# A change to a kernel

A Trainium2 kernel in raw Bass. Each change is traced through the code before it is run; then its result is given, and at the end why.

## The inputs

From the reference program:

~~~python
D_MODEL = 1024
BATCH = 1
SEQ = 256
DEPTH = 2
GRID_W = 64
HEAD_DIM = 128
ATTN_WIDTH = D_MODEL
N_HEADS = ATTN_WIDTH // HEAD_DIM
N_KV_HEADS = 2
GROUP = N_HEADS // N_KV_HEADS
KV_WIDTH = N_KV_HEADS * HEAD_DIM
Q_BLOCK = 128
ROPE_THETA = 10000.0
ROPE_HALF = HEAD_DIM // 2
POOL_WINDOWS = (2, 4, 8, 16)
N_POOL_GROUPS = 4
POOL_WIDTH = D_MODEL // 2
POOL_GROUP_DIM = POOL_WIDTH // N_POOL_GROUPS
IN_COLS = ATTN_WIDTH + 2 * KV_WIDTH + POOL_WIDTH + 2 * D_MODEL
N_PEER_HEADS = 8
PEER_QUERY_DIM = 512
SUBKEY_DIM = PEER_QUERY_DIM // 2
N_KEYS = 128
N_EXPERTS = N_KEYS * N_KEYS
PEER_TOPK = 16
TOKEN_BLOCK = 128
N_ADA = 6
EPS = 1e-6
DEPTH_2 = 4
N_MIXERS = 3
HEAD_DIM_2 = 64
ROT_DIM = HEAD_DIM_2 // 4
ROPE_THETA_2 = 500000.0
NORM_EPS = 1e-6
D_FF = 4 * D_MODEL
DIFF_HEADS = D_MODEL // (2 * HEAD_DIM_2)
DIFF_QK_WIDTH = DIFF_HEADS * 2 * HEAD_DIM_2
DIFF_V_DIM = 2 * HEAD_DIM_2
DIFF_IN = 2 * DIFF_QK_WIDTH + DIFF_HEADS * DIFF_V_DIM
DENSE_Q_BLOCK = 128
MOBA_TOPK = 3
def setup_inputs(seed=0):
    out = dict(first_inputs(seed))
    for name, value in second_inputs(seed + 1).items():
        if name != "x":
            out[name + "_2"] = value
    return out
def setup_inputs(seed=0):
    import zlib
    import numpy as np
    out = dict(_drawn_inputs(seed))
    spreads = {}
    factors = {'q_norm_w': 8.0,
     'k_norm_w': 8.0,
     'pool_scale': 2.972,
     'mlp_norm_g_2': 3.204,
     'diff_lam_q2_2': 4.059,
     'diff_subln_g_2': 3.852,
     'swa_b_in_2': 25.668,
     'swa_sinks_2': 18.377,
     'final_norm_g_2': 7.86}
    for name, (base, spread) in spreads.items():
        noise = np.random.default_rng([zlib.crc32(name.encode()), seed]).standard_normal(out[name].shape)
        drawn = base * np.exp(spread * noise) if base else spread * noise
        out[name] = __import__('jax').numpy.asarray(drawn.astype(out[name].dtype))
    for name, factor in factors.items():
        out[name] = (out[name] * factor).astype(out[name].dtype)
    return out
~~~

## The kernel

This version passes the check below. Parts that the changes do not touch are left out, as marked.

~~~python
from contextlib import ExitStack
import concourse.bass as bass
import numpy as np
from concourse import mybir
F32 = mybir.dt.float32
F32R = mybir.dt.float32r
I32 = mybir.dt.int32
U32 = mybir.dt.uint32
ALU = mybir.AluOpType
ACT = mybir.ActivationFunctionType
AX = mybir.AxisListType.X
P = 128
D = 1024
S = 256
NT = S // P
KC = D // P
UC = 512
RING = 4
RING2 = 2
NPC = 4
# ... lines 21 to 24 left out
NQ1, NKV1 = 8, 2
NPG = 4
PH = 8
NKEY = 128
# ... lines 29 to 37 stand in the diff
D_FF = 4096
SWA_IN = 1280
# ... lines 40 to 51 stand in the diff
        lo, hi = COFF[name]
        t[:, lo:hi] = a.reshape(P, hi - lo)
    put("ident", np.eye(P, dtype=np.float32))
    tok = np.arange(S)
    inv1 = (1.0 / (np.float32(10000.0) ** (np.arange(0, 64, 2, dtype=np.float32) / np.float32(64)))).astype(np.float32)
    ang = np.stack([(tok // 64).astype(np.float32)[:, None] * inv1,
# ... lines 58 to 66 left out
    for w in POOL_WINDOWS:
        lo = np.clip(tok - w // 2, 0, S)
        hi = np.clip(tok + w // 2, 0, S)
        m = ((k >= lo[:, None]) & (k < hi[:, None])) / (hi - lo)[:, None].astype(np.float64) - np.eye(S)
        pools.append(m.T.reshape(NT, P, S))
# ... lines 72 to 77 stand in the diff
        self.nsub, self.join, self.width, self.vcol = nsub, join, width, vcol
        self.kshare, self.vshare, self.nblk, self.scale, self.mask = kshare, vshare, nblk, scale, mask
        self.nout = nsub // join
    def score_operands(self, s):
# ... lines 82 to 102 left out
    def __init__(self, ring=RING):
        self.ring = ring
        self.unit = 0
        self.lin = 0
# ... lines 107 to 122 left out
UNIT_AT = {u: (i % RING, 16 * (i // RING + 1)) for i, u in enumerate(FIRST_UNITS)}
# ... lines 124 to 130 left out
def program(nc, T, out):
    with ExitStack() as ctx:
        def sb(name, shape, dt=F32):
            return ctx.enter_context(nc.sbuf_tensor(name, shape, dt))
# ... lines 135 to 141 stand in the diff
        ident = cst("ident")
        x = sb("x_res", [P, NT, D])
        xn = sb("xn", [P, NT, D])
        xT_at = nc.sbuf_base
        xT = sb("xT", [P, KC, S])
        tokb = sb("tokb", [P, NT, D])
# ... lines 148 to 150 left out
        ring = sb("ring", [P, RING, KC, UC])
        vbuf_at = nc.sbuf_base
        vbuf = sb("vbuf", [P, GB, D])
        rowb = sb("rowb", [P, 2, D])
        prow = sb("prow", [P, P])
# ... lines 156 to 162 left out
        pr = sb("pr", [P, 2, NT, S])
        pT = sb("pT", [P, 2, NT, S])
# ... lines 165 to 175 left out
        posfl = sb("posfl", [P, 4, TOPK])
        base_f = sb("base_f", [P, 1])
# ... lines 178 to 180 left out
        eidx = sb("eidx", [P, 4, TOPK], U32)
# ... lines 182 to 185 left out
        actw = sb("actw", [P, 4, TOPK])
        lin = ctx.enter_context(nc.psum_tensor("lin", [P, 4, 512], F32))
        psT = ctx.enter_context(nc.psum_tensor("psT", [P, 2, 512], F32))
        psS = ctx.enter_context(nc.psum_tensor("psS", [P, 2, 512], F32))
        ubuf = proj[:, :, :].rearrange("p t (b d) -> p (t b) d", d=D)
        poolw = vbuf[:, 0:4, :]
        qkT = vbuf[:, 4:8, :].rearrange("p b (h s) -> p (b h) s", s=S)
        mT = pT[:, :, :, :].rearrange("p a b s -> p (a b) s")
        mixT = pr[:, :, :, :].rearrange("p a b s -> p (a b) s")
        qTx = sm[:, :, :, :].rearrange("p a b s -> p (a b) s")
# ... lines 196 to 202 stand in the diff
        sc2 = xn[:, :, :].rearrange("p t (b n) -> p (t b) n", n=256)
        bias_row = vbuf[:, 0:2, :].rearrange("p a d -> p (a d)")
        def split_tensor(name, shape, at):
            return nc.alloc_sbuf_tensor_at(name, shape, F32R, offset=at)
        ws = split_tensor("weights_split", [P, NPC, 2, D], ring_at + 2 * 4 * KC * UC)
        xh = split_tensor("xT_high", [P, KC, S], xT_at)
        xl = split_tensor("xT_low", [P, KC, S], vbuf_at + 2 * 4 * D)
# ... lines 210 to 219 left out
        s_const = sem("const_loaded")
# ... lines 221 to 232 left out
        p_tr = sem("params_transposed")
# ... lines 234 to 255 left out
        sk_used = sem("sub_keys_copied")
        q_done = sem("peer_query_done")
        q_used = sem("peer_query_copied")
        ps_done = sem("peer_scores_done")
# ... lines 260 to 273 stand in the diff
        lo_ready = sem("piece_low_ready")
        pc_used = sem("piece_used")
        xh_ready = sem("xT_high_ready")
# ... lines 277 to 282 left out
        dchain = sem("dve_step")
        achain = sem("act_step")
# ... lines 285 to 288 left out
        waits_met = sem("waits_met")
        cleared = [ld, sk_ld, [s_par, s_poolw, x_ready, n_sq, n_rec, n_rstd,
                   xn_ready, tr_done, tr_used, lin_done, lin_used, p_tr, p_col, s_cact, s_ada,
# ... lines 292 to 299 stand in the diff
                eng.sem_inc(waits_met, 1)
        def layer_end(eng, l):
            eng.sem_inc(arrive, 1)
            wait_loop(eng, go, l + 1)
# ... lines 304 to 310 stand in the diff
                n = C.unit
                slot, _ = C.next_slot()
                if n >= RING:
                    sp.wait_ge(*used[n - RING])
                used.append(used_up)
                dst = ring[:, slot, :, :].rearrange("p k n -> p (k n)")[:, 0:kc * cols]
# ... lines 317 to 319 left out
            with sp.Fori(0, DEPTH) as l:
                C = Counts()
                used.clear()
                sp.dma_start(prow[0:48, :], T["ada_b"][l].rearrange("(r j) -> r j", j=P)).then_inc(s_par, 16)
                sp.dma_start(prow[48:56, :], T["norm_mix_w"][l].rearrange("(r j) -> r j", j=P)).then_inc(s_par, 16)
                sp.dma_start(prow[56:64, :], T["norm_ffn_w"][l].rearrange("(r j) -> r j", j=P)).then_inc(s_par, 16)
                sp.dma_start(prow[64:72, :], T["c"].rearrange("a (r j) -> (a r) j", j=P)).then_inc(s_par, 16)
                sp.dma_start(prow[72:76, :], T["pool_scale"][l].rearrange("(r j) -> r j", j=P)).then_inc(s_par, 16)
                sp.dma_start(wrow[:, 0, :], T["q_norm_w"][l].rearrange("(a d) -> a d", a=1).to_broadcast([P, HD1])).then_inc(s_par, 16)
                sp.dma_start(wrow[:, 1, :], T["k_norm_w"][l].rearrange("(a d) -> a d", a=1).to_broadcast([P, HD1])).then_inc(s_par, 16)
                sp.dma_start(mixw[:, :, :], T["pool_mix_w"][l].rearrange("g c d -> c g d")).then_inc(s_par, 16)
                for g in range(2):
                    lo = (3 * g + 2) * D
                    sp.dma_start(rowb[:, g, :], T["ada_b"][l][lo:lo + D].rearrange("(a d) -> a d", a=1).to_broadcast([P, D])).then_inc(s_par, 16)
# ... lines 334 to 338 left out
                sp.dma_start(poolw, T["w_pool_o"][l].rearrange("(k p) n -> p k n", p=P)).then_inc(s_poolw, 16)
# ... lines 340 to 343 left out
                def head_loads(h, j, first):
# ... lines 345 to 348 left out
                    sp.dma_start(ring[:, j, :, :], cols_of(T["w_query"][l], h * UC, UC)
                                 if isinstance(h, int) else
                                 T["w_query"][l].rearrange("(k p) (h n) -> h p k n", p=P, n=UC)[h]).then_inc(ld[j], 16)
                    if first:
                        sp.wait_ge(lin_done, 13)
# ... lines 354 to 359 stand in the diff
                    for j in range(2):
                        head_loads(2 * hp + j, j, False)
                sp.wait_ge(x_ready, 2)
                wait_loop(sp, arrive, 4 * l + 4, alone=True)
# ... lines 364 to 366 left out
                sp.sem_inc(go, 1)
            C = Counts(RING2)
            sp.dma_start(rowb[:, 0, :], T["final_norm_w"].rearrange("(a d) -> a d", a=1).to_broadcast([P, D])).then_inc(s_par, 16)
            sp.dma_start(rowb[:, 1, :], T["final_norm_g_2"].rearrange("(a d) -> a d", a=1).to_broadcast([P, D])).then_inc(s_par, 16)
            sp.dma_start(prow[0:32, :], T["attn_norm_g_2"].rearrange("l (r j) -> (l r) j", j=P)).then_inc(s_par, 16)
            sp.dma_start(prow[32:64, :], T["mlp_norm_g_2"].rearrange("l (r j) -> (l r) j", j=P)).then_inc(s_par, 16)
            sp.dma_start(posi[:, :], T["positions_2"].rearrange("a (t p) -> p (a t)", p=P)).then_inc(s_par, 16)
            sp.dma_start(wrow[:, 0:2, :], T["diff_subln_g_2"].rearrange("(a l) d -> a l d", a=1).to_broadcast([P, 2, P])).then_inc(s_par, 16)
            sp.dma_start(sinks[:, :], T["swa_sinks_2"].to_broadcast([P, 16])).then_inc(s_par, 16)
            sp.dma_start(bias_row[:, 0:SWA_IN], T["swa_b_in_2"].to_broadcast([P, SWA_IN])).then_inc(s_par, 16)
            for i, m in enumerate(MIXERS2):
                slot = i // 3
                if m is DIFF:
                    if slot:
                        sp.wait_ge(lam_x, 1)
                    for v, name in enumerate(("q1", "k1", "q2", "k2")):
                        sp.dma_start(lamv[:, v, :], T[f"diff_lam_{name}_2"][slot:slot + 1, :].to_broadcast([P, HD2])).then_inc(lam_e, 16)
# ... lines 384 to 415 left out
        def _(pe):
            def tr_group(C, srcs):
                if C.tr >= 2:
                    pe.wait_ge(tr_used, C.tr - 1)
                for n, src in enumerate(srcs):
                    mm = pe.transpose(psT[:, C.tr % 2, n * P:(n + 1) * P], src, ident)
# ... lines 422 to 431 left out
            def linear(C, lhs, kc, rhs, cols):
# ... lines 433 to 435 left out
                for t in range(NT):
                    for k in range(kc):
                        mm = pe.matmul(lin[:, pair + t, 0:cols], lhs[:, k, t * P:(t + 1) * P], rhs[:, k, :],
# ... lines 439 to 441 left out
            def linear_units(C, lhs, n, cols=UC):
                for _ in range(n):
                    slot, landed = C.next_slot()
# ... lines 445 to 447 left out
            def attention(C, m):
# ... lines 449 to 462 left out
                for i in range(m.nsub + 4):
                    if i < m.nsub:
# ... lines 465 to 468 left out
                        for t in range(NT):
                            n = m.keys(t)
                            mm = pe.matmul(psS[:, g % 2, t * S:t * S + n], qkT[lo:hi, qb, t * P:(t + 1) * P],
# ... lines 472 to 474 left out
                    if o is not None:
# ... lines 476 to 479 left out
                        for n, (kt, t) in enumerate(m.blocks()):
                            mm = pe.transpose(psT[:, g % 2, n * P:(n + 1) * P],
# ... lines 482 to 488 left out
            def values(C, m, o):
# ... lines 490 to 495 left out
                for t in range(NT):
                    mine = [(n, kt) for n, (kt, tt) in enumerate(m.blocks()) if tt == t]
                    for n, kt in mine:
                        mm = pe.matmul(lin[:, g % 2, t * m.width:(t + 1) * m.width],
# ... lines 500 to 502 left out
            def ada_sum(n):
                pe.wait_ge(acc_ready, n + 1)
                acc = ada_acc[:, n % 2, :]
                row = {4: psS[:, 1, :], 5: psT[:, 1, :], 10: lin[:, 2, :], 11: lin[:, 3, :]}
                if n in row:
                    mm = pe.matmul(row[n], ones, acc, start=True, stop=True)
                else:
                    for j in range(4):
                        mm = pe.matmul(psS[:, 0, 4 * n + j:4 * n + j + 1], acc[:, j * P:(j + 1) * P], ones[:, 0:1],
# ... lines 512 to 514 left out
            with pe.Fori(0, DEPTH) as l:
# ... lines 516 to 525 left out
                for n in range(8):
                    slot, landed = UNIT_AT["in", n]
                    pe.wait_ge(ld[slot], landed)
# ... lines 529 to 535 left out
                for g in range(NPG):
                    for kt in range(NT):
                        lo = COFF["pool"][0] + (g * NT + kt) * S
                        mm = pe.matmul(psS[:, g // 2, (g % 2) * S:(g % 2 + 1) * S],
                                       proj[:, kt, 1536 + g * P:1536 + (g + 1) * P], const[:, lo:lo + S],
                                       start=(kt == 0), stop=(kt == NT - 1))
                mm.then_inc(pl_mm, 1)
                ada_sum(10)
                pe.wait_ge(pl_cp, 1)
                for g in range(NPG):
                    mm = pe.matmul(psS[:, g // 2, (g % 2) * S:(g % 2 + 1) * S], mixw[:, g, :], mT[:, g, :],
                                   start=True, stop=True)
                mm.then_inc(pl_mm, 1)
# ... lines 549 to 552 left out
                for n in range(2):
                    slot, landed = C.next_slot()
                    pe.wait_ge(ld[slot], landed)
# ... lines 556 to 563 left out
                for n in range(2):
                    slot, landed = C.next_slot()
                    pe.wait_ge(ld[slot], landed)
# ... lines 567 to 570 left out
                def query(h, j, first):
                    wait_loop(pe, sk_ld[j], 16 if isinstance(h, int) and h < 2 else (h - j) * 8 + 16)
                    if not (isinstance(h, int) and h == 0):
                        wait_loop(pe, ps_used, h)
                        wait_loop(pe, q_used, h)
# ... lines 576 to 592 stand in the diff
                                mm = pe.matmul(psS[:, 1, (2 * t + q) * NKEY:(2 * t + q + 1) * NKEY],
# ... lines 594 to 608 stand in the diff
                    for k in range(0, KC, 4):
                        tr_group(C, [xT[:, k + b, t * P:(t + 1) * P] for b in range(4)])
                pe.wait_ge(tr_used, C.tr)
# ... lines 612 to 618 stand in the diff
                        expert_sum(2 * hp, 0, t)
                    query(2 * hp + 2, 0, False)
                    for t in range(NT):
                        expert_sum(2 * hp + 1, 1, t)
# ... lines 623 to 629 stand in the diff
                C.lin += 2
                layer_end(pe, l)
            C = Counts(RING2)
            pe.wait_ge(s_par, 128)
            pe.transpose(psT[:, 0, 0:64], prow[0:64, :], ident[0:64, 0:64]).then_inc(p_tr, 1)
# ... lines 635 to 639 left out
            def linear2(cols):
# ... lines 641 to 643 left out
                for p in range(NPC):
                    pe.wait_ge(lo_ready, NPC * C.unit + p + 1)
                    for t in range(NT):
                        for kk in range(2):
# ... lines 648 to 650 left out
                            mm = three(lin[:, pair + t, 0:cols], (xh[:, k, tok], xl[:, k, tok]), w,
                                       k == 0, k == KC - 1)
                    mm.then_inc(pc_used, 1)
                C.next_slot()
                C.lin += 1
            for i, m in enumerate(MIXERS2):
# ... lines 657 to 676 left out
                def up(n, b, q0):
                    if not (isinstance(n, int) and n + ub < 2):
                        wait_loop(pe, rl_done, n + (ub - 1))
                    for p in range(NPC):
                        wait_loop(pe, lo_ready, q0 + (p + 1))
                        for k in range(KC):
                            w = [ws[:, p, q, k * P:(k + 1) * P] for q in range(2)]
                            mm = three((psT, psS)[b][:, p // 2, (p % 2) * S:(p % 2 + 1) * S], w,
                                       (xh[:, k, :], xl[:, k, :]), k == 0, k == KC - 1)
                        mm.then_inc(pc_used, 1)
                def down(n, b, q0, last=False):
                    wait_loop(pe, a_done, n + (ub + 1))
                    for p in range(NPC):
                        wait_loop(pe, lo_ready, q0 + (p + 1))
                        for t in range(NT):
                            a = [a_s[:, b, q, p * S + t * P:p * S + (t + 1) * P] for q in range(2)]
                            for half in range(2):
                                w = [ws[:, p, q, half * 512:(half + 1) * 512] for q in range(2)]
                                mm = three(lin[:, 2 * half + t, :], a, w, False, last and p == NPC - 1)
# ... lines 696 to 709 left out
        def _(act):
            chain = [0]
            def link(ins):
                chain[0] += 1
                ins.then_inc(achain, 1)
                act.wait_ge(achain, chain[0])
# ... lines 716 to 764 left out
            act.wait_ge(s_const, 32)
            with act.Fori(0, DEPTH) as l:
# ... lines 767 to 784 left out
                act.activation(mT.rearrange("p a s -> p (a s)"), psS[:, :, :].rearrange("p b n -> p (b n)"), ACT.Copy).then_inc(pl_cp, 1)
                act.wait_ge(pl_mm, 2)
                act.wait_ge(pt_done, C.out)
                for g in range(NPG):
                    a = act.activation(mixT[:, g, :], psS[:, g // 2, (g % 2) * S:(g % 2 + 1) * S], ACT.Copy, scale=pcol[:, 72 + g:73 + g])
                a.then_inc(pl_cp, 1)
                C.x += 1
                act.wait_ge(tr_used, 4 + 5 + 4)
                norm(C)
                def query_copies(h):
# ... lines 795 to 801 stand in the diff
                    cb = NT * j + t
                    c = (h - j) * 2 + cb
                    wait_loop(act, idx_ready, c + 1)
                    act.activation(eg[:, cb, :], tops[:, cb, :], ACT.Exp, bias=nmx[:, cb, :],
# ... lines 806 to 816 stand in the diff
                    for t in range(NT):
                        expert_weights(2 * hp, 0, t)
                    query_copies(2 * hp + 2)
                    for t in range(NT):
                        expert_weights(2 * hp + 1, 1, t)
                query_copies(PH - 1)
# ... lines 823 to 831 left out
            def high_at(slot, landed, q0, kind, w, first=False):
                wait_loop(act, ld[slot], landed)
                for p in range(NPC):
                    if not first:
                        wait_loop(act, pc_used, q0 + (p + 1 - NPC))
                    act.activation(part(p, 0, kind, w), raw_piece(slot, p, kind, w), ACT.Copy).then_inc(hi_ready, 1)
            def high(kind="flat", w=D):
                q0 = NPC * C.unit
                slot, landed = C.next_slot()
                high_at(slot, landed, q0, kind, w, first=(q0 == 0))
            def xT_high(C, gains):
                for k in range(0, KC, 2):
# ... lines 844 to 846 left out
                    else:
                        for b in range(2):
                            a = act.activation(xh[:, k + b, :], psT[:, C.tr % 2, b * S:(b + 1) * S], ACT.Copy,
                                               scale=gains[:, k + b:k + b + 1])
                    a.then_inc(xh_ready, 1)
                    C.tr += 1
            for i, m in enumerate(MIXERS2):
# ... lines 854 to 860 left out
                for n in range(1, n_in + 1):
                    if n < n_in:
                        high(w=w_in)
                    if m is not SWA:
                        act.wait_ge(pc_used, NPC * (C.unit - (n < n_in)))
                        pair = 2 * (C.lin % 2)
                        act.activation(proj[:, :, (n - 1) * UC:n * UC], lin[:, pair:pair + 2, :], ACT.Copy).then_inc(lin_used, 1)
# ... lines 868 to 896 left out
                with act.Fori(0, 3) as r:
                    for b in range(2):
                        n = 2 * r + (b + 1)
                        landed = 32 * r + 16 * b
# ... lines 901 to 915 left out
        def _(dve):
            chain = [0]
            def link(ins):
                chain[0] += 1
                ins.then_inc(dchain, 1)
                dve.wait_ge(dchain, chain[0])
# ... lines 922 to 1089 left out
            def ada_unit(n):
                slot, landed = UNIT_AT["ada", n]
# ... lines 1092 to 1108 left out
            def gate_row(a, half, src):
                dve.wait_ge(s_ada, 6 * a + 5 + half)
                row = rowb[:, a, half * UC:(half + 1) * UC]
# ... lines 1112 to 1115 left out
            with dve.Fori(0, DEPTH) as l:
# ... lines 1117 to 1159 left out
                dve.sem_inc(qk_ready, 1)
# ... lines 1161 to 1164 left out
                dve.sem_inc(tok_ready, 1)
# ... lines 1166 to 1170 left out
                for n in range(4):
# ... lines 1172 to 1178 left out
                    dve.sem_inc(lin_used, 1)
                    C.lin += 1
                link(dve.tensor_tensor(xn[:, :, :], xn[:, :, :], tokb[:, :, :], ALU.add))
                dve.sem_inc(merged_ready, 1)
# ... lines 1183 to 1186 left out
                dve.sem_inc(u_free, GB)
# ... lines 1188 to 1193 left out
                def topk(h, j, t):
                    cb = NT * j + t
                    restart_chain()
                    if t == 0:
                        wait_loop(dve, ps_done, h + 1)
                        link(dve.tensor_copy(topb[:, :, 0, :], psS[:, 1, :].rearrange("p (a n) -> p a n", n=NKEY)))
                        dve.sem_inc(ps_used, 1)
# ... lines 1201 to 1203 left out
                    grid = [P, TOPK, TOPK]
                    def down(a):
                        return a.rearrange("p (a b) -> p a b", b=1).to_broadcast(grid)
                    def along(a):
                        return a.rearrange("p (a b) -> p a b", a=1).to_broadcast(grid)
                    def m(q):
# ... lines 1210 to 1216 stand in the diff
                    link(dve.tensor_scalar(posu[:, 2, :], posu[:, 0, :], 15, None, ALU.bitwise_and))
                    link(dve.tensor_copy(posfl[:, 0:2, :], posu[:, 1:3, :]))
                    for q in range(2):
                        link(dve.tensor_tensor(m(2 + q), down(posfl[:, q, :]), along(cst("iota")), ALU.is_equal))
                        link(dve.tensor_tensor(m(4 + q), m(2 + q), along(idxf[:, q, :]), ALU.mult))
# ... lines 1222 to 1230 stand in the diff
                        n = 16 * cb + k
                        wait_loop(dve, u_ld[n % GB], l * LANDED + (h - j) * 64 + 16 * (n // GB + 1))
                        dve.tensor_tensor_reduce(ubuf[:, n % GB, :], ubuf[:, n % GB, :], tokb[:, t, :], 1.0, 0.0,
                                                 ALU.mult, ALU.add, hdot[:, cb, k:k + 1]).then_inc(h_ready, 1)
                    wait_loop(dve, gate_ready, c + 1, alone=True)
                    restart_chain()
                    link(dve.reciprocal(ers[:, cb, 1:2], ers[:, cb, 0:1]))
# ... lines 1238 to 1249 stand in the diff
                            dots(2 * hp + j, j, t)
                            topk(2 * hp + j + 1, 1 - j, t)
                for t in range(NT):
# ... lines 1253 to 1259 stand in the diff
                layer_end(dve, l)
            def rope2(h0, nh):
                for t in range(NT):
                    v = proj[:, t, h0 * HD2:(h0 + nh) * HD2].rearrange("p (h d) -> p h d", d=HD2)
                    x1, x2 = v[:, :, 0:8], v[:, :, 8:16]
                    co = cs2[:, 0, t, :].rearrange("p (a f) -> p a f", a=1).to_broadcast([P, nh, 8])
# ... lines 1266 to 1276 left out
            dve.wait_ge(p_tr, 1)
            dve.tensor_copy(pcol[:, 0:64], psT[:, 0, 0:64]).then_inc(p_col, 1)
            link(dve.tensor_copy(posf[:, :], posi[:, :]))
            for t in range(NT):
                ins = dve.tensor_scalar(ang[:, 0, t, :], cst("inv"), posf[:, t:t + 1], None, ALU.mult)
# ... lines 1282 to 1298 left out
            dve.sem_inc(rope_arg, 1)
            norm(C, (rowb[:, 0, :], x))
            dve.sem_inc(x_ready, 1)
# ... lines 1302 to 1304 left out
            for i, m in enumerate(MIXERS2):
# ... lines 1306 to 1354 left out
                if m is DIFF:
# ... lines 1356 to 1358 left out
                    dve.sem_inc(hn_sq, 1)
# ... lines 1360 to 1366 left out
                dve.sem_inc(tok_ready, 1)
# ... lines 1368 to 1374 left out
                def square(n, b):
                    wait_loop(dve, rl_done, n + (ub + 1))
                    dve.tensor_tensor(rl(b), rl(b), rl(b), ALU.mult).then_inc(sq_done, 1)
                def act_low(n, b):
                    wait_loop(dve, ahi_done, n + (ub + 1))
                    dve.tensor_tensor(a_s[:, b, 1, :], rl(b), a_s[:, b, 0, :].bitcast(F32), ALU.subtract).then_inc(a_done, 1)
# ... lines 1381 to 1401 left out
            norm(C, (rowb[:, 1, :], xn))
            dve.sem_inc(xn_ready, 2)
        @block.gpsimd
# ... lines 1405 to 1434 stand in the diff
    from concourse.bass_utils import run_bass_kernel_spmd as _run
    nc = _bacc.Bacc("TRN2", target_bir_lowering=False, num_devices=1)
    arrays, tensors = {}, {}
    for name in INS1 + INS2:
        a = np.ascontiguousarray(inputs[name])
        arrays[f"in_{name}"] = a
        tensors[name] = nc.dram_tensor(f"in_{name}", a.shape, mybir.dt.from_np(a.dtype), kind="ExternalInput").ap()
    arrays["in_consts"] = const_table()
    tensors["consts"] = nc.dram_tensor("in_consts", (P, CW), F32, kind="ExternalInput").ap()
# ... lines 1444 to 1447 left out
~~~

## The check

Each version is built for the chip and then run in the instruction-level simulator with its race detector on. The run must end, and the outputs must be finite and agree with the reference within bounds. A version can fail by a data race, a semaphore race, a deadlock, NaN or inf, wrong values, a read of memory that it has not written, or a refusal by the build. The simulator fills memory that was never written with NaN and refuses most reads of bytes that still belong to an earlier tile.

## Change 1, to the kernel above

~~~diff
--- before.py
+++ after.py
@@ -29,9 +29,10 @@
 NEXP = NKEY * NKEY
 TOPK = 16
 GB = 8
-DB = 4
-V0 = GB + 2 * NT * TOPK
+NSET = 4
+SETROWS = TOPK // NSET
 LANDED = 16 * PH * NT * TOPK // GB
+VLANDED = 16 * SETROWS * PH * NT
 DEPTH2 = 4
 HD2 = 64
 ROT = 16
@@ -40,12 +41,14 @@
 NSWA = 4
 POOL_WINDOWS = (2, 4, 8, 16)
 CONSTS = [("ident", 128), ("cos", 128), ("sin", 128), ("zero", 512), ("causal", 512),
-          ("band", 512), ("pool", 2048), ("inv", 8), ("iota", 16)]
+          ("band", 512), ("pool", 2048), ("inv", 8), ("iota", 16),
+          ("m32", 128), ("g16", 16), ("m8", 128)]
 COFF = {}
 CW = 0
 for _n, _w in CONSTS:
     COFF[_n] = (CW, CW + _w)
     CW += _w
+CRES = COFF["m8"][0]
 def const_table():
     t = np.zeros((P, CW), np.float32)
     def put(name, a):
@@ -72,6 +75,10 @@
     put("pool", np.stack(pools).astype(np.float32).transpose(2, 0, 1, 3))
     put("inv", np.broadcast_to((np.float32(500000.0) ** (-np.arange(0, ROT, 2, dtype=np.float32) / np.float32(ROT))).astype(np.float32), (P, 8)))
     put("iota", np.broadcast_to(np.arange(16, dtype=np.float32), (P, 16)))
+    row = np.arange(P)
+    put("m8", (row[:, None, None] % 8 == np.arange(8)[None, :, None]) & np.ones((1, 1, 16), bool))
+    put("g16", row[:, None] // 8 == np.arange(16)[None, :])
+    put("m32", np.arange(32)[None, None, :] == 8 * np.arange(4)[None, :, None] + row[:, None, None] // 16)
     return t
 class Mixer:
     def __init__(self, nsub, join, width, vcol, kshare, vshare, nblk, scale, mask):
@@ -135,7 +142,7 @@
         def sem(name):
             return ctx.enter_context(nc.semaphore(name))
         ctx.enter_context(nc.allow_non_contiguous_dma(reason="small parameter vectors"))
-        const = sb("const", [P, CW])
+        const = sb("const", [P, CRES])
         def cst(name):
             lo, hi = COFF[name]
             return const[:, lo:hi]
@@ -196,7 +203,25 @@
         skT = pT[:, 0, :, :].rearrange("p a (b k) -> p (a b) k", k=NKEY)
         topb = rope_t[:, :, :].rearrange("p a (b n) -> p a b n", b=2)
         skn = ring[:, 2, 0:2, :].rearrange("p j (q d) -> p j q d", q=2)
-        diag = ring[:, 3, 0, :].rearrange("p (b n) -> p b n", b=DB)
+        m8 = prow
+        wst = rowb[:, 0, :].rearrange("p (b g c) -> p b g c", b=2, g=TOPK)
+        small = pT[:, 1, :, :].rearrange("p a s -> p (a s)")
+        rep_i = small[:, 0:2 * P].rearrange("p (b n) -> p b n", b=2)
+        rep_w = small[:, 2 * P:3 * P]
+        eidxT = small[:, 3 * P:3 * P + 4 * TOPK].bitcast(U32).rearrange("p (b n) -> p b n", b=4)
+        ring3 = ring[:, 3, :, :].rearrange("p k n -> p (k n)")
+        ring2 = ring[:, 2, 2:8, :].rearrange("p k n -> p (k n)")
+        pr1 = pr[:, :, :, :].rearrange("p a b s -> p (a b s)")
+        def vrow(i):
+            if i < 8:
+                return vbuf[:, i, :]
+            if i < 12:
+                return ring3[:, (i - 8) * D:(i - 7) * D]
+            return ring2[:, (i - 12) * D:(i - 11) * D] if i < 15 else pr1
+        def idx_at(cb):
+            return psS[:, 0, 32 * (cb % 2):32 * (cb % 2) + TOPK]
+        def w_at(cb):
+            return psS[:, 0, 32 * (cb % 2) + 16:32 * (cb % 2) + 32]
         mixw = vbuf[:, 7, 512:1024].rearrange("p (g n) -> p g n", g=NPG)
         ones = vbuf[:, 7, 0:P]
         ada_acc = rope_t[:, :, :].rearrange("p (a b) n -> p a (b n)", a=2)
@@ -260,14 +285,19 @@
         ps_used = sem("peer_scores_copied")
         idx_ready = sem("expert_indices_ready")
         u_ld = [sem(f"u_rows_landed{i}") for i in range(GB)]
-        v_ld = [sem(f"v_rows_landed{i}") for i in range(GB)]
+        v_ld = [sem(f"v_set_landed{i}") for i in range(NSET)]
         u_free = sem("u_buffer_free")
-        v_free = sem("v_buffer_free")
+        v_free = sem("v_set_free")
+        s_m8 = sem("spread_mask_loaded")
+        ri_ready = sem("indices_spread")
+        it_done = sem("indices_by_pair_done")
+        it_used = sem("indices_by_pair_copied")
+        rw_ready = sem("weights_spread")
+        wt_done = sem("weights_by_pair_done")
+        wst_ready = sem("expert_weight_columns_ready")
         h_ready = sem("expert_dots_ready")
         gate_ready = sem("router_exp_ready")
         gelu_ready = sem("gelu_ready")
-        w_ready = sem("expert_weights_ready")
-        dg_done = sem("diag_ready")
         rl_done = sem("relu_done")
         a_done = sem("mlp_act_ready")
         hi_ready = sem("piece_high_ready")
@@ -292,8 +322,9 @@
                    acc_ready, qk_ready, hn_sq, hn_rs, sc_done, sc_used, sm_max,
                    ex_done, pn_done, pt_copied, pt_done, pv_done, pv_used, pl_mm, pl_cp, tok_ready,
                    merged_ready, sk_done, sk_used, q_done, q_used, ps_done, ps_used,
-                   idx_ready, u_free, v_free, h_ready, gate_ready, gelu_ready, w_ready,
-                   dg_done, rl_done, a_done, dchain, achain]]
+                   idx_ready, u_free, v_free, h_ready, gate_ready, gelu_ready,
+                   s_m8, ri_ready, it_done, it_used, rw_ready, wt_done, wst_ready,
+                   rl_done, a_done, dchain, achain]]
         def wait_loop(eng, s, value, alone=False):
             eng.wait_ge(s, value)
             if alone and not isinstance(value, int):
@@ -304,7 +335,7 @@
         block = ctx.enter_context(nc.Block())
         @block.sync
         def _(sp):
-            sp.dma_start(const[:, :], T["consts"]).then_inc(s_const, 16)
+            sp.dma_start(const[:, :], T["consts"][:, 0:CRES]).then_inc(s_const, 16)
             sp.dma_start(x[:, :, :], T["x"][0].rearrange("(t p) d -> p t d", p=P)).then_inc(s_const, 16)
             used = []
             def unit(C, src, used_up, kc=KC, cols=UC):
@@ -354,6 +385,8 @@
                     else:
                         wait_loop(sp, sk_done, h - 1)
                     sp.dma_start(skn[:, j, :, :], T["sub_keys"][l].rearrange("h q n d -> h n q d")[h]).then_inc(sk_ld[j], 16)
+                sp.wait_ge(p_tr, 1)
+                sp.dma_start(m8[:, :], T["consts"][:, CRES:CW]).then_inc(s_m8, 16)
                 head_loads(0, 0, True)
                 head_loads(1, 1, True)
                 with sp.Fori(1, PH // 2) as hp:
@@ -576,17 +609,18 @@
                         wait_loop(pe, sk_used, h)
                     for q in range(2):
                         for c in range(2):
-                            mm = pe.transpose(psS[:, 0, (2 * q + c) * NKEY:(2 * q + c + 1) * NKEY],
+                            mm = pe.transpose(psT[:, 0, (2 * q + c) * NKEY:(2 * q + c + 1) * NKEY],
                                               skn[:, j, q, c * P:(c + 1) * P], ident)
                     mm.then_inc(sk_done, 1)
                     wait_loop(pe, ld[j], (h - j) * 8 + 16 * (qbase + 1))
-                    for b in range(4):
+                    for b in (2, 3, 0, 1):
+                        if b == 0:
+                            wait_loop(pe, sk_used, h + 1)
                         for k in range(KC):
                             mm = pe.matmul(psT[:, b // 2, (b % 2) * S:(b % 2 + 1) * S], ring[:, j, k, b * P:(b + 1) * P],
                                            xT[:, k, :], start=(k == 0), stop=(k == KC - 1))
                     mm.then_inc(q_done, 1)
                     wait_loop(pe, q_used, h + 1)
-                    wait_loop(pe, sk_used, h + 1)
                     for t in range(NT):
                         for q in range(2):
                             for c in range(2):
@@ -594,15 +628,27 @@
                                                qTx[:, 2 * q + c, t * P:(t + 1) * P], skT[:, 2 * q + c, :],
                                                start=(c == 0), stop=(c == 1))
                     mm.then_inc(ps_done, 1)
-                def expert_sum(h, j, t):
-                    for k in range(TOPK):
-                        n = 16 * (NT * j + t) + k
-                        wait_loop(pe, dg_done, (h - j) * 32 + n + 1)
-                        wait_loop(pe, v_ld[n % GB], l * LANDED + (h - j) * 64 + 16 * (n // GB + 1))
+                def indices_by_pair(c, cb):
+                    wait_loop(pe, ri_ready, c + 1)
+                    if not (isinstance(c, int) and c < 2):
+                        wait_loop(pe, it_used, c - 1)
+                    pe.matmul(idx_at(cb), rep_i[:, cb % 2, :], cst("g16"), start=True, stop=True,
+                              skip_group_check=True).then_inc(it_done, 1)
+                def expert_sum(h, j, t, ahead=True):
+                    cb = NT * j + t
+                    c = (h - j) * 2 + cb
+                    wait_loop(pe, rw_ready, c + 1)
+                    pe.matmul(w_at(cb), rep_w, cst("g16"), start=True, stop=True, skip_group_check=True).then_inc(wt_done, 1)
+                    wait_loop(pe, wst_ready, c + 1)
+                    for s in range(NSET):
+                        if s == 2 and ahead:
+                            indices_by_pair(c + 2, cb + 2)
+                        wait_loop(pe, v_ld[s], l * VLANDED + (h - j) * 128 + 64 * (cb + 1))
                         for half in range(2):
-                            mm = pe.matmul(lin[:, 2 * half + t, :], diag[:, n % DB, :],
-                                           vbuf[:, n % GB, half * 512:(half + 1) * 512], start=False, stop=False,
-                                           skip_group_check=True)
+                            for b in range(4):
+                                mm = pe.matmul(lin[32 * b:32 * b + 32, 2 * half + t, :], wst[:, cb % 2, 4 * b + s, :],
+                                               vrow(SETROWS * s + b)[:, half * 512:(half + 1) * 512], start=False, stop=False,
+                                               skip_group_check=True)
                         mm.then_inc(v_free, 1)
                 query(0, 0, True)
                 for t in range(NT):
@@ -612,7 +658,9 @@
                 pe.wait_ge(lin_used, C.lin)
                 for b in range(4):
                     mm = pe.matmul(lin[:, b, :], ident, cst("zero"), start=True, stop=False, skip_group_check=True)
-                pe.sem_inc(v_free, V0)
+                pe.sem_inc(v_free, NSET)
+                indices_by_pair(0, 0)
+                indices_by_pair(1, 1)
                 with pe.Fori(0, PH // 2 - 1) as hp:
                     query(2 * hp + 1, 1, False)
                     for t in range(NT):
@@ -623,7 +671,7 @@
                 query(PH - 1, 1, False)
                 for j in range(2):
                     for t in range(NT):
-                        expert_sum(PH - 2 + j, j, t)
+                        expert_sum(PH - 2 + j, j, t, ahead=(j == 0))
                 for b in range(4):
                     mm = pe.matmul(lin[:, b, :], ident, cst("zero"), start=False, stop=True, skip_group_check=True)
                 mm.then_inc(lin_done, 2)
@@ -795,7 +843,7 @@
                     if not (isinstance(h, int) and h == 0):
                         wait_loop(act, ps_done, h)
                     wait_loop(act, sk_done, h + 1)
-                    act.activation(skT.rearrange("p a k -> p (a k)"), psS[:, 0, :], ACT.Copy).then_inc(sk_used, 1)
+                    act.activation(skT.rearrange("p a k -> p (a k)"), psT[:, 0, :], ACT.Copy).then_inc(sk_used, 1)
                     wait_loop(act, q_done, h + 1)
                     act.activation(qTx.rearrange("p a s -> p (a s)"), psT[:, :, :].rearrange("p b n -> p (b n)"), ACT.Copy).then_inc(q_used, 1)
                 def expert_weights(h, j, t):
@@ -806,11 +854,6 @@
                                    accum_out=ers[:, cb, 0:1]).then_inc(gate_ready, 1)
                     wait_loop(act, h_ready, c * 16 + 16)
                     act.activation(gel[:, cb, :], hdot[:, cb, :], ACT.Gelu).then_inc(gelu_ready, 1)
-                    wait_loop(act, w_ready, c + 1)
-                    for k in range(TOPK):
-                        n = 16 * cb + k
-                        wait_loop(act, v_free, (h - j) * 32 + (n + 1 - DB + V0))
-                        act.activation(diag[:, n % DB, :], ident, ACT.Copy, scale=actw[:, cb, k:k + 1]).then_inc(dg_done, 1)
                 query_copies(0)
                 with act.Fori(0, PH // 2 - 1) as hp:
                     query_copies(2 * hp + 1)
@@ -1210,7 +1253,7 @@
                         return sc2[:, q, :].rearrange("p (a b) -> p a b", a=TOPK)
                     link(dve.tensor_tensor(m(0), down(vals[:, 0, :]), along(vals[:, 1, :]), ALU.add))
                     if not (isinstance(h, int) and h < 2):
-                        wait_loop(dve, v_free, h * 32 + (16 * t + 16 + V0 - 64), alone=True)
+                        wait_loop(dve, v_free, h * 8 + (4 * t - 8), alone=True)
                     top16(sc2[:, 0, :], sc2[:, 1, :], 256, tops[:, cb, :], posu[:, 0, :])
                     link(dve.tensor_scalar(nmx[:, cb, :], tops[:, cb, 0:1], -1.0, None, ALU.mult))
                     link(dve.tensor_scalar(posu[:, 1, :], posu[:, 0, :], 4, None, ALU.logical_shift_right))
@@ -1222,9 +1265,20 @@
                         link(dve.tensor_reduce(posfl[:, 2 + q, :], m(4 + q), AX, ALU.add))
                     link(dve.scalar_tensor_tensor(out=posfl[:, 0, :], in0=posfl[:, 2, :], scalar=float(NKEY), in1=posfl[:, 3, :],
                                                   op0=ALU.mult, op1=ALU.add))
-                    link(dve.tensor_scalar(eidx[:, cb, :], posfl[:, 0, :], base_f[:, 0:1], None, ALU.add))
+                    link(dve.tensor_scalar(posfl[:, 1, :], posfl[:, 0, :], base_f[:, 0:1], None, ALU.add))
+                    link(dve.tensor_copy(eidx[:, cb, :], posfl[:, 1, :]))
                     dve.sem_inc(idx_ready, 1)
-                def dots(h, j, t):
+                    if not (isinstance(h, int) and h == 0):
+                        wait_loop(dve, it_done, h * 2 + (t - 1))
+                    dve.tensor_tensor(rep_i[:, cb % 2, :].rearrange("p (a k) -> p a k", k=TOPK),
+                                      along8(posfl[:, 1, :]), m8[:, :].rearrange("p (a k) -> p a k", k=TOPK),
+                                      ALU.mult).then_inc(ri_ready, 1)
+                def along8(a):
+                    return a.rearrange("p (a k) -> p a k", a=1).to_broadcast([P, 8, TOPK])
+                def take_indices(c, cb):
+                    wait_loop(dve, it_done, c + 1)
+                    dve.tensor_copy(eidxT[:, cb % 4, :], idx_at(cb)).then_inc(it_used, 1)
+                def dots(h, j, t, ahead=True):
                     cb = NT * j + t
                     c = (h - j) * 2 + cb
                     for k in range(TOPK):
@@ -1238,12 +1292,25 @@
                     wait_loop(dve, gelu_ready, c + 1)
                     link(dve.scalar_tensor_tensor(out=actw[:, cb, :], in0=eg[:, cb, :], scalar=ers[:, cb, 1:2], in1=gel[:, cb, :],
                                                   op0=ALU.mult, op1=ALU.mult))
-                    dve.sem_inc(w_ready, 1)
+                    dve.tensor_tensor(rep_w.rearrange("p (a k) -> p a k", k=TOPK), along8(actw[:, cb, :]),
+                                      m8[:, :].rearrange("p (a k) -> p a k", k=TOPK), ALU.mult).then_inc(rw_ready, 1)
+                    if ahead:
+                        take_indices(c + 1, cb + 1)
+                    if not (isinstance(h, int) and h == 0):
+                        wait_loop(dve, v_free, h * 8 + 4 * t)
+                    wait_loop(dve, wt_done, c + 1)
+                    grid = [P, 4, 4, 32]
+                    dve.tensor_tensor(wst[:, cb % 2, :, :].rearrange("p (b s) n -> p b s n", b=4),
+                                      cst("m32").rearrange("p (a s n) -> p a s n", a=1, s=4).to_broadcast(grid),
+                                      w_at(cb).rearrange("p (b s n) -> p b s n", b=4, s=4).to_broadcast(grid),
+                                      ALU.mult).then_inc(wst_ready, 1)
+                dve.wait_ge(s_m8, 16)
                 topk(0, 0, 0)
                 for t in range(NT):
                     for k in range(0, KC, 4):
                         tr_copy(C, lambda b: tokb[:, t, (k + 2 * b) * P:(k + 2 * b + 2) * P])
                 topk(0, 0, 1)
+                take_indices(0, 0)
                 with dve.Fori(0, PH // 2 - 1) as hp:
                     for j in range(2):
                         for t in range(NT):
@@ -1253,7 +1320,7 @@
                     dots(PH - 2, 0, t)
                     topk(PH - 1, 1, t)
                 for t in range(NT):
-                    dots(PH - 1, 1, t)
+                    dots(PH - 1, 1, t, ahead=(t == 0))
                 restart_chain()
                 link(dve.tensor_scalar(base_f[:, :], base_f[:, :], float(NEXP), None, ALU.add))
                 residual(C, rowb[:, 1, :])
@@ -1405,30 +1472,49 @@
         def _(pool):
             table = {"u": T["expert_u"].rearrange("l e d -> (l e) d"), "v": T["expert_v"].rearrange("l e d -> (l e) d")}
             with pool.Fori(0, DEPTH) as l:
-                def gathers(hbase, j, t):
-                    cb = NT * j + t
-                    wait_loop(pool, idx_ready, hbase * 2 + cb + 1)
-                    for which, buf, landed, in_use, credit in (("u", ubuf, u_ld, h_ready, u_free), ("v", vbuf, v_ld, v_free, None)):
+                def u_row(hbase, cb, k):
+                    n = 16 * cb + k
+                    if k == 0:
+                        wait_loop(pool, idx_ready, hbase * 2 + cb + 1)
+                    if isinstance(hbase, int) and hbase == 0:
+                        if n >= GB:
+                            pool.wait_ge(h_ready, n - GB + 1)
+                        else:
+                            pool.wait_ge(u_free, n + 1)
+                    else:
+                        wait_loop(pool, h_ready, hbase * 32 + (n - GB + 1), alone=True)
+                    pool.indirect_dma_start(
+                        out=ubuf[:, n % GB, :], out_offset=None, in_=table["u"],
+                        in_offset=bass.IndirectOffsetOnAxis(ap=eidx[:, cb, k:k + 1], axis=0),
+                    ).then_inc(u_ld[n % GB], 16)
+                def v_row(hbase, cb, i):
+                    s, b = i // SETROWS, i % SETROWS
+                    c = hbase * 2 + cb
+                    if i == 0:
+                        wait_loop(pool, it_used, c + 1)
+                    if b == 0:
+                        wait_loop(pool, v_free, 4 * c + (s + 1), alone=True)
+                    g = 4 * b + s
+                    pool.indirect_dma_start(
+                        out=vrow(i), out_offset=None, in_=table["v"],
+                        in_offset=bass.IndirectOffsetOnAxis(ap=eidxT[:, cb % 4, g:g + 1], axis=0),
+                    ).then_inc(v_ld[s], 16)
+                for k in range(TOPK):
+                    u_row(0, 0, k)
+                for cb in range(1, 4):
+                    for k in range(TOPK):
+                        u_row(0, cb, k)
+                        v_row(0, cb - 1, k)
+                with pool.Fori(1, PH // 2) as hp:
+                    for k in range(TOPK):
+                        u_row(2 * hp, 0, k)
+                        v_row(2 * hp - 2, 3, k)
+                    for cb in range(1, 4):
                         for k in range(TOPK):
-                            n = 16 * cb + k
-                            if credit is None:
-                                wait_loop(pool, in_use, hbase * 32 + (n + 1 + V0 - GB), alone=True)
-                            elif isinstance(hbase, int) and hbase == 0:
-                                if n >= GB:
-                                    pool.wait_ge(in_use, n - GB + 1)
-                            else:
-                                wait_loop(pool, in_use, hbase * 32 + (n - GB + 1), alone=True)
-                            pool.indirect_dma_start(
-                                out=buf[:, n % GB, :], out_offset=None, in_=table[which],
-                                in_offset=bass.IndirectOffsetOnAxis(ap=eidx[:, cb, k:k + 1], axis=0),
-                            ).then_inc(landed[n % GB], 16)
-                for j in range(2):
-                    for t in range(NT):
-                        gathers(0, j, t)
-                with pool.Fori(1, PH // 2) as hp:
-                    for j in range(2):
-                        for t in range(NT):
-                            gathers(2 * hp, j, t)
+                            u_row(2 * hp, cb, k)
+                            v_row(2 * hp, cb - 1, k)
+                for k in range(TOPK):
+                    v_row(PH - 2, 3, k)
                 layer_end(pool, l)
 def kernel(**inputs):
     import concourse.bacc as _bacc
~~~

### Trace

1. Hunks in order.
- Constants: `DB`, `V0` go; `NSET = 4`, `SETROWS = 4`, `VLANDED = 16*4*8*2 = 1024`.
- Tables `m32`, `g16`, `m8` added; `const` becomes `CRES` columns wide.
- `diag` goes. New views: `m8 = prow`, `wst` on `rowb[:,0]`, `rep_i`/`rep_w`/`eidxT` on `pT[:,1]`, `vrow` over `vbuf`, ring slot 3, ring slot 2 rows 2:8 and `pr`; `idx_at`/`w_at` in `psS` bank 0.
- Semaphores: `v_ld` has 4; seven new ones are in `cleared`.
- SP: loads `m8` after `p_tr >= 1`.
- PE: sub-key transposes move to `psT[:,0]`; query order 2,3,0,1; `indices_by_pair`; new `expert_sum`; `v_free` credit 4.
- ACT: `skT` read from `psT[:,0]`; diag writes removed.
- DVE: new `v_free` counts, `rep_i`, `rep_w`, `take_indices`, `wst`.
- Pool: `u_row`/`v_row` interleaved; new `u_free` wait.

2. `m8` over `prow`. Does the DMA overwrite `prow` too early? It follows `sp.wait_ge(p_tr, 1)`. The in-loop transpose of `prow` is left out. The reader is closed by `dve.wait_ge(s_m8, 16)`. The next layer's `prow` loads come after `wait_loop(sp, arrive, 4*l+4)`.

3. Query in `psT`. Bank 0 takes the transposes after `q_used >= h`. b=2,3 write bank 1 while ACT reads bank 0; b=0 waits `sk_used >= h+1`. Closed by that wait.

4. Layout. `rep_i[p, a*16+k] = idx[p,k]*(p%8==a)`. Times `g16`: out[(a,k), g] = idx[8g+a, k]. In `expert_sum`, g = 4b+s; `m32[p,s,n]` is 1 at n = 8s + p//16, so the output partition is 32b+8s+a = 8g+a, the right token. `vrow(4s+b)` is gathered with `g = 4*b+s`; consistent. `w_at` has 16 columns = b4·s4·n1. The `wst` instruction has one PSUM input. Outputs start at partitions 0/32/64/96, legal column tiles.

5. `v_ld` counts. Each chunk adds 4×16 = 64 per set; the wait `(h-j)*128 + 64*(cb+1)` equals 64(c+1); 16 chunks give 1024 = `VLANDED`. The next chunk's set s waits `v_free >= 4c+s+1`, so no early increments mix in.

6. `v_free` counts. After credit 4, set s of chunk c brings it to 4c+s+5. Pool's wait for chunk c, 4c+s+1, is set s of chunk c−1 done: correct. `dots` waits h*8+4t = 4c, which is chunk c−2 finished, freeing `wst[cb%2]`. `topk` waits 4c−8, chunk c−4 finished, as the old count did. `rep_i` reuse waits `it_done >= c-1`, matmul c−2 done. `rep_w` reuse follows `wt_done >= c` waited in the previous `dots`.

7. Deadlock? PE order: I0, I1, query(1), W0, sets 0-1, I2, sets 2-3, W1, ... DVE order: topk0, topk1, T0, dots0 [rw0, T1, wst0], topk2, dots1 [rw1, T2, wst1]. I2 needs `ri_ready >= 3` (topk(1,1,0), needing `ps_done >= 2` from query(1), issued earlier) and `it_used >= 1`. Pool interleaves u(cb) with v(cb−1): v(0) needs `it_used >= 1`, given before dots0; u(1,k≥8) needs `h_ready` 17+ from dots1, and v(0,9..15) stand behind it. Sets 2-3 of chunk 0 therefore need dots1's reduces; those need topk2, which needs nothing from sets 2-3. T2 in dots1 needs I2, issued before set 2. For chunk c: u(c+1) needs `idx_ready >= c+2` from topk(c+1), done before dots(c). No cycle. The totals end at 16 for `it_done` and `it_used`.

8. `psS` bank 0 is now shared by PE writes and DVE reads. Columns: `idx_at` 0:16 or 32:48, `w_at` 16:32 or 48:64, all 128 partitions, one bank. The Trainium skill, "PSUM — Partial Sum Buffer", states that two engines in one bank and quadrant collide even on disjoint columns, and that guards go by bank. Each pair is tested:
- T0 (`dve.tensor_copy(eidxT[:, 0, :], idx_at(0))`) waits only `it_done >= 1`. I1 waits `ri_ready >= 2`, raised by topk(0,0,1), the DVE instruction just before T0; with c = 1 < 2 the `it_used` wait is skipped. I1 writes columns 32:48 while T0 reads 0:16, and nothing orders them. I0 and I1 stand back to back on PE and T0 waits for I0 alone, so once topk(0,0,1) has raised `ri_ready` to 2, I1 can run just as T0 reads.
- W0 waits `rw_ready >= 1`, raised by the `rep_w` multiply. DVE's next instruction is T1, waiting `it_done >= 2`, long met. W0 writes 16:32 while T1 reads 32:48, both released by the same event, and `wt_done` is waited only after T1.
- Middle trip, c = 6: W6 against T7, the same shape; PE's earlier `it_used >= c-1` waits reach only T6.
- I(c+2) against the `wst` read of `w_at(c)`: closed by `wait_loop(pe, wst_ready, c + 1)`.
So there is an unordered bank conflict in the first chunk of layer 0 and in every chunk but the last.

9. First I0 against earlier readers of `psS` bank 0: ACT's `mixT` copy precedes `pl_cp`; PE's wait on its second increment is left out. `start=True` clears only bank 0 bits, and each matmul there is single.

10. V rows on aliased buffers. `pr` (`mixT`), ring slot 3 and `vbuf` (`poolw`, `qkT`) are first gathered after `it_used >= 1`, downstream of query(0) on PE and hence of those earlier matmuls. Ring slot 2 rows 2:8 do not overlap `skn` rows 0:2. `wst` overwrites `rowb[:,0]` after the mixer residual on DVE; `rowb[:,1]` is untouched. `small` is `pT[:,1]`, `skT` is `pT[:,0]`; `mT` readers finish before the query.

11. `eidxT[cb%4]` rewrite. T(c+1) in dots(c) overwrites the indices of chunk c−3. The previous `dots` waited `v_free >= 4(c-1)`, chunk c−3 summed, so its gathers landed. The `eidx` rewrite follows dots(c−4), which waited on every `u_ld`. Closed by those waits.

12. Build. `const` grows by 144 columns, 576 bytes; the total cannot be formed from the printed lines. `eidxT` is a 4-byte bitcast. The `wst` operands are written with three free dimensions, the two inputs with a zero step in one of them. Index values stay below 32768, products with 0/1 masks; the Trainium skill does not say whether the fp32 matmul is exact here.

13. Weighing. Counts, layout and ordering of SBUF buffers close. The open fault is step 8: PE matmuls into `psS` bank 0 unordered against DVE's `take_indices` reads of the same bank, first I1 against T0, then W(c) against T(c+1). It needs no special schedule, since no semaphore links the pairs. A build refusal is possible but unshown. The forecast is a data race by PSUM bank conflict.

Verdict before the run: it fails with a data race (chance of passing: 17 in 100).

### Result

The version failed with a data race.

~~~text
PsumBankConflict: PSUM bank conflict (core 0): PE WRITE(psS) and the earlier DVE READ(psS) both use PSUM bank 6, partitions 0-31, and nothing orders them: the earlier instruction is DVE instruction #374 and engine PE is only synchronized with DVE instructions through #373.
Prior Instruction I-9727 : DVE TensorCopy wait:S[indices_by_pair_done]>=1 out=[dt.uint32@pT_set+896:[[1024, 128], [1, 16]]] in=[dt.float32@psS_set:[[1024, 128], [1, 16]]]  update:S[indices_by_pair_copied]++1
Current Instruction I-1312 :  PE Matmult wait:S[indices_spread]>=2 out=[dt.float32@psS_set+32:[[1024, 128], [1, 16]]] in=[dt.float32@const_set+4120:[[4136, 128], [1, 16]], dt.float32@pT_set+640:[[1024, 128], [1, 128]]] start_tensor_calc=True stop_tensor_calc=True tile_size=(128, 128) tile_position=(0, 0)  update:S[indices_by_pair_done]++1
~~~

## Trying a fix

Step 8: I-1312 is I1, waiting `indices_spread>=2`; I-9727, DVE #374, is T0, while PE knows DVE only through #373. Both touch bank 6. I1 must await T0's `it_used`; the sibling T(c+1) must follow W(c) through `wt_done`, which every `dots` already awaits.

~~~diff
--- before.py
+++ after.py
@@ -631,6 +631,6 @@
                 def indices_by_pair(c, cb):
                     wait_loop(pe, ri_ready, c + 1)
-                    if not (isinstance(c, int) and c < 2):
-                        wait_loop(pe, it_used, c - 1)
+                    if not (isinstance(c, int) and c == 0):
+                        wait_loop(pe, it_used, c)
                     pe.matmul(idx_at(cb), rep_i[:, cb % 2, :], cst("g16"), start=True, stop=True,
                               skip_group_check=True).then_inc(it_done, 1)
@@ -1295,9 +1295,9 @@
                     dve.tensor_tensor(rep_w.rearrange("p (a k) -> p a k", k=TOPK), along8(actw[:, cb, :]),
                                       m8[:, :].rearrange("p (a k) -> p a k", k=TOPK), ALU.mult).then_inc(rw_ready, 1)
-                    if ahead:
-                        take_indices(c + 1, cb + 1)
                     if not (isinstance(h, int) and h == 0):
                         wait_loop(dve, v_free, h * 8 + 4 * t)
                     wait_loop(dve, wt_done, c + 1)
+                    if ahead:
+                        take_indices(c + 1, cb + 1)
                     grid = [P, 4, 4, 32]
                     dve.tensor_tensor(wst[:, cb % 2, :, :].rearrange("p (b s) n -> p b s n", b=4),
~~~

Each PE write to the shared bank now follows the preceding DVE read, and each DVE read follows the preceding write. I(c+1) precedes W(c), and v(c-1) is issued before v(c+1) can block Pool, so the later T(c+1) closes no cycle. Counts and space are unchanged. The remaining risk is a fault behind the first: a reused buffer, the column-tiled sums, or the exactness of transposed indices. Passing is likelier than not. Chance of passing: 72 in 100.

The patched version passed the check.

The run confirms that the patched version passes; it was not run on a chip. The patch cures the fault in both pairs, though neither edit was tested alone. "must await" and "must follow" are too strong: T0 waiting `it_done >= 2`, or W(c) waiting for T(c+1), would order them too. With the patch, T(c+1) also stands behind the `v_free` wait, which the cure does not need.

## Why change 1 failed

The deciding rule is in the Trainium skill, "PSUM — Partial Sum Buffer": two engines in one bank and quadrant collide even at disjoint columns. On a chip an overlap would bring error status 1004 and, mostly, wrong data read, here expert indices. Before the change this bank took sub-key transposes that ACT copied out, guarded by `sk_used`, and `diag` was built in SBUF.

The trace in hindsight. Step 8 decided it, naming the reported pair; its second pair, the `w_at` matmul against `take_indices(c + 1, cb + 1)`, is closed in the patched version.

Step 8, "reach only T6", is false: before W6 the last such wait is I7's `it_used >= 6`, which covers T0 to T5. Step 7, "v(0,9..15) stand behind it", is false: `u_row(0, 1, 8)` precedes `v_row(0, 0, 8)`, so v(0,8..15) do.

Step 5 gives the next chunk's set s the wait `v_free >= 4c+s+1`; with c the chunk whose landing wait is 64(c+1), that is chunk c's own wait, and the next chunk's is 4c+s+5.

Steps 2 and 9, and step 10's account of `rowb[:,0]`, rested on left-out lines. The run settles step 12's build doubt; the outputs that rest on the fp32 index matmul agree in the simulator for the patched version, not run on a chip.

To carry over. When a change packs several small matmul outputs into different columns of one PSUM bank, check every two accesses, reads and writes alike, that different engines among PE, DVE and ACT make to that bank and quadrant, not only those to the same columns, and include the first trips where a slot-reuse wait is skipped.
